# A change to a kernel

A Trainium2 kernel in raw Bass. Each change is traced through the code before it is run; then its result is given, and at the end why.

## The inputs

From the reference program:

~~~python
D_MODEL = 1024
BATCH = 1
SEQ = 512
DEPTH = 1
DEC_BATCH = 8
DEC_SEQ = 4
PAST_LEN = 2048
PAGE_SIZE = 128
HEAD_DIM = 64
ROT_DIM = HEAD_DIM // 4
ROPE_THETA = 500000.0
H_A = 8
KV_A = 2
H_IDX = 8
D_IDX = 64
TOPK_IDX = 256
QBLK_A = 128
H_B = 8
MOBA_BLOCK = 256
TOPK_BLK = 3
QBLK_B = 32
N_GROUPS = 4
EXPERTS_PER_GROUP = 8
N_EXPERTS = N_GROUPS * EXPERTS_PER_GROUP
TOPK_EXPERT = 2
D_EXPERT = 256
MOE_BLK = 128
RMS_EPS = 1e-6
MIX_SPLIT = (H_A * HEAD_DIM, KV_A * HEAD_DIM, KV_A * HEAD_DIM, H_IDX * D_IDX, D_IDX, H_IDX,
             H_B * HEAD_DIM, H_B * HEAD_DIM, H_B * HEAD_DIM, D_MODEL, D_MODEL)
D_IN = sum(MIX_SPLIT)
kernel_name = 'dsa_moba_gated_hier_moe_step'
_drawn_inputs = setup_inputs
def setup_inputs(seed: int = 0) -> dict:
    key = jax.random.key(seed)
    ks = jax.random.split(key, 24)
    n_pages = PAST_LEN // PAGE_SIZE
    n_pool = (DEC_BATCH * n_pages * 5) // 4
    nrm = jax.random.normal
    f32 = jnp.float32
    page_table = jax.random.permutation(ks[7], n_pool)[:DEC_BATCH * n_pages].reshape(DEC_BATCH, n_pages).astype(jnp.int32)
    return {
        'x_prompt': nrm(ks[0], (BATCH, SEQ, D_MODEL), f32),
        'x_sample': nrm(ks[1], (DEC_BATCH, DEC_SEQ, D_MODEL), f32),
        'cache_k_a': nrm(ks[2], (DEPTH, n_pool, PAGE_SIZE, KV_A, HEAD_DIM), f32),
        'cache_v_a': nrm(ks[3], (DEPTH, n_pool, PAGE_SIZE, KV_A, HEAD_DIM), f32),
        'cache_k_idx': nrm(ks[4], (DEPTH, n_pool, PAGE_SIZE, D_IDX), f32),
        'cache_k_b': nrm(ks[5], (DEPTH, n_pool, PAGE_SIZE, H_B, HEAD_DIM), f32),
        'cache_v_b': nrm(ks[6], (DEPTH, n_pool, PAGE_SIZE, H_B, HEAD_DIM), f32),
        'page_table': page_table,
        'w_in': nrm(ks[8], (DEPTH, D_MODEL, D_IN), f32) * D_MODEL ** -0.5,
        'w_br_a': nrm(ks[9], (DEPTH, H_A * HEAD_DIM, D_MODEL), f32) * (H_A * HEAD_DIM) ** -0.5,
        'w_br_b': nrm(ks[10], (DEPTH, H_B * HEAD_DIM, D_MODEL), f32) * (H_B * HEAD_DIM) ** -0.5,
        'w_out': nrm(ks[11], (DEPTH, D_MODEL, D_MODEL), f32) * D_MODEL ** -0.5,
        'g_mix': 1.0 + 0.01 * nrm(ks[12], (DEPTH, D_MODEL), f32),
        'g_ffn': 1.0 + 0.01 * nrm(ks[13], (DEPTH, D_MODEL), f32),
        'w_grp': nrm(ks[14], (DEPTH, D_MODEL, N_GROUPS), f32) * D_MODEL ** -0.5,
        'b_grp': 0.01 * nrm(ks[15], (DEPTH, N_GROUPS), f32),
        'w_exp': nrm(ks[16], (DEPTH, D_MODEL, N_EXPERTS), f32) * D_MODEL ** -0.5,
        'b_exp': 0.01 * nrm(ks[17], (DEPTH, N_EXPERTS), f32),
        'w_e_gate': nrm(ks[18], (DEPTH, N_EXPERTS, D_MODEL, D_EXPERT), f32) * D_MODEL ** -0.5,
        'w_e_up': nrm(ks[19], (DEPTH, N_EXPERTS, D_MODEL, D_EXPERT), f32) * D_MODEL ** -0.5,
        'w_e_down': nrm(ks[20], (DEPTH, N_EXPERTS, D_EXPERT, D_MODEL), f32) * D_EXPERT ** -0.5,
        'g_final': 1.0 + 0.01 * nrm(ks[21], (D_MODEL,), f32),
    }
def setup_inputs(seed=0):
    import zlib
    import numpy as np
    out = dict(_drawn_inputs(seed))
    spreads = {}
    factors = {'b_grp': 27.272, 'b_exp': 4.233, 'g_final': 30.141, 'g_mix': 2.82, 'g_ffn': 3.025}
    for name, (base, spread) in spreads.items():
        noise = np.random.default_rng([zlib.crc32(name.encode()), seed]).standard_normal(out[name].shape)
        drawn = base * np.exp(spread * noise) if base else spread * noise
        out[name] = __import__('jax').numpy.asarray(drawn.astype(out[name].dtype))
    for name, factor in factors.items():
        out[name] = (out[name] * factor).astype(out[name].dtype)
    return out
~~~

## The kernel

This version passes the check below. Parts that the changes do not touch are left out, as marked.

~~~python
from contextlib import ExitStack
import numpy as np
import concourse.bass as bass
from concourse import mybir
F32 = mybir.dt.float32
F32R = mybir.dt.float32r
I32 = mybir.dt.int32
ALU = mybir.AluOpType
ACT = mybir.ActivationFunctionType
AX = mybir.AxisListType
P = 128
D = 1024
KD = D // P
SEQ = 512
TP = SEQ // P
NB, NQ = 8, 4
SR = NB * NQ
TT = TP + 1
# ... lines 19 to 22 left out
SLOT = 8
# ... lines 24 to 26 left out
NCK = PAST // (P * SLOT_B)
POOL = NB * NPG * 5 // 4
NR = 8
HD = 64
ROT = HD // 4
THETA = 500000.0
H = 8
PAIRS = H // 2
KVW = 2 * HD
QW = H * HD
# ... lines 37 to 41 left out
NG, EPG = 4, 8
NE = NG * EPG
# ... lines 44 to 46 left out
IDX_SCALE = H ** -0.5 * HD ** -0.5
# ... lines 48 to 62 left out
def rows_of(t):
    return P if t < TP else SR
def const_pack():
    cols, at = [], {}
    def put(name, a):
        full = np.zeros((P, a.shape[1]), np.float32)
        full[:a.shape[0]] = a
        at[name] = (sum(c.shape[1] for c in cols), a.shape[1])
        cols.append(full)
    i = np.arange(P)
    put("ident", np.eye(P))
# ... lines 74 to 81 left out
    both = [(own + 4 * NQ * g == np.arange(SR)[None, :]) * 1.0 for g in range(2)]
    head = row // NQ % H
    put("gathered", np.concatenate(both, axis=1))
    put("spread", np.tile(np.concatenate([x.T for x in both], axis=1), (P // SR, 1)))
# ... lines 86 to 88 left out
    put("gathered_j", np.concatenate([x * (head % 4 == j)[:, None] for j in range(4) for x in both], axis=1))
    put("head_of", (head[:, None] == np.arange(H)[None, :]) * 1.0)
    put("own_b", (head[:, None] == np.arange(QW)[None, :] // HD) * 1.0)
    put("own_a", (head[:, None] // 4 == np.arange(KVW)[None, :] // HD) * 1.0)
    put("before", (i[:, None] < i[None, :]) * 1.0)
    half = ROT // 2
    inv = np.float32(THETA) ** (-np.arange(half, dtype=np.float32) / np.float32(half))
    pos = np.concatenate([np.arange(SEQ), PAST + np.tile(np.arange(NQ), NB)])
    ang = (pos.astype(np.float32)[:, None] * inv.astype(np.float32)[None, :]).astype(np.float64)
# ... lines 98 to 105 left out
    for_rows = np.concatenate([np.where((x @ seen) > 0, 0.0, MASKED) for x in both], axis=1)
# ... lines 107 to 118 left out
    return np.concatenate(cols, axis=1), at
# ... lines 120 to 122 left out
        self.eng, self.sem, self.n = eng, sem, {}
# ... lines 124 to 134 left out
        sem = ready or self.sem
# ... lines 136 to 147 left out
def build(nc, a, o):
    with ExitStack() as ctx:
        def sb(name, shape, dt=F32):
            return ctx.enter_context(nc.sbuf_tensor(name, shape, dt))
# ... lines 152 to 159 left out
        s.va = sb("va", [SR, KVW])
        s.wi = sb("wi", [P, TT, H])
        s.bank = ctx.enter_context(nc.psum_tensor("bank", [P, 8, 512], F32))
        s.h2 = nc.dram_tensor("h2_rows", (NTOK, D), F32, kind="Internal").ap()
        s.y = nc.dram_tensor("expert_rows", (2 * NTOK, D), F32, kind="Internal").ap()
        s.logit = sb("logit", [P, TT, NG + NE])
        s.w12 = sb("w12", [P, 2, TT])
        s.xp = s.hT[:, :, :].rearrange("p k r -> p (k r)")[:, 0:TP * D].rearrange("p (t d) -> p t d", d=D)
        with ExitStack() as attn:
# ... lines 169 to 173 left out
            with ExitStack() as samp:
# ... lines 175 to 178 left out
                s.kbS, s.vbS = ss("kbS", [P, PAIRS, SR]), ss("vbS", [SR, QW])
                s.ring = ss("ring", [P, NR, SLOT_B * QW])
                with nc.cleanup_on_exit():
                    s.arrived = [nc.alloc_semaphore(f"sm_in{r}") for r in range(NR)]
                    with ExitStack() as qkv:
                        def sq(name, shape, dt=F32):
                            return qkv.enter_context(nc.sbuf_tensor(name, shape, dt))
# ... lines 186 to 193 stand in the diff
                            prompt(nc, s, a)
                    with nc.cleanup_on_exit():
                        sample(nc, s, a)
            s.wo, s.uT = sa("w_o", [P, KD, D]), sa("uT", [P, KD, NTOK])
            s.xs = sa("x_sample", [SR, D])
# ... lines 199 to 214 left out
def sample_sets():
    b, a = [(g, c) for g in range(2) for c in range(NCK)], [(g, f) for g in range(2) for f in range(2)]
    return [(kind, *at) for kind, sets in (("b", b), ("a", a), ("vb", b), ("va", a)) for at in sets]
UNITS = [(*at, u) for at in sample_sets() for u in range(4)]
# ... lines 219 to 222 left out
def gather_unit(pool, s, a, n):
    kind, g, c, u = UNITS[n]
    b = 4 * g + u
    e, wide = (SLOT_B, SLOT_B * QW) if kind in ("b", "vb") else (SLOT, SLOT * KVW)
    index = s.rows_b[:, b * NCK + c:b * NCK + c + 1] if kind in ("b", "vb") else s.rows[:, 2 * b + c:2 * b + c + 1]
    cache = a[("cache_v_" if kind[0] == "v" else "cache_k_") + kind[-1]][0]
    r, _ = place_of(n)
    pool.indirect_dma_start(s.ring[:, r, 0:wide], None, cache.rearrange("g (p e) h d -> (g p) (e h d)", e=e),
                            bass.IndirectOffsetOnAxis(index, 0)).then_inc(s.arrived[r], 16)
def project(nc, s, a, o):
    w_in = a["w_in"][0].rearrange("(k p) n -> p k n", p=P)
    GROUPS = ["kv", "qi", "qa", "kb", "qb", "vb"]
    COLS = {"kv": [(C_KA, 2 * KVW), (C_KI, HD + H)], "qi": [(C_QI, QW)], "qa": [(C_QA, QW)],
            "kb": [(C_KB, QW)], "qb": [(C_QB, QW)], "vb": [(C_VB, QW)]}
    WID = {g: sum(w for _, w in COLS[g]) for g in GROUPS}
    ITEMS = [(g, t) for g in GROUPS for t in range(TT)]
    NNAT = 3
    KI0 = 2 * KVW
# ... lines 241 to 244 left out
    with ExitStack() as ctx:
        def sb(name, shape, dt=F32):
            return ctx.enter_context(nc.sbuf_tensor(name, shape, dt))
        def sem(name):
            return nc.alloc_semaphore(name)
# ... lines 250 to 260 left out
        rt = sb("rt", [P, 2, H, ROT])
# ... lines 262 to 270 left out
        w_used = sem("pj_w_used")
        one_ready, ss_ready, mean_ready, root_ready = (sem("pj_" + n) for n in ("one", "square", "mean", "root"))
        h_ready, hT_done, hT_kept = sem("pj_h_ready"), sem("pj_hT_done"), sem("pj_hT_kept")
        proj_done, nat_ready = sem("pj_proj_done"), sem("pj_nat_ready")
        rot_ready, tr_done, tr_kept = sem("pj_rot_ready"), sem("pj_tr_done"), sem("pj_tr_kept")
# ... lines 276 to 282 stand in the diff
        natural = [n for n, (g, t) in enumerate(ITEMS) if g != "vb"]
        order = {n: i for i, n in enumerate(natural)}
        def n_chunks(g):
            return 3 if g == "kv" else 4
        def nat_stores(upto, ring):
            n = 0
            for i in range(ring, upto, NNAT):
                g, t = ITEMS[natural[i]]
                n += {"kv": 3, "kb": 1 if t < TP else 4}.get(g, 0)
            return 16 * n
        @block.sync
        def _(sp):
            def weights(gi):
                at = 0
                for c, n in COLS[GROUPS[gi]]:
                    sp.dma_start(w[:, gi % 2, :, at:at + n], w_in[:, :, c:c + n]).then_inc(w_in_s[gi % 2], 16)
                    at += n
            def tokens(t):
                sp.dma_start(x[:, t, :], a["x_prompt"][0, t * P:(t + 1) * P, :]).then_inc(x_in[t], 16)
            n_id = AT["ident"][1]
            tokens(0)
            sp.dma_start(s.consts[:, 0:n_id], a["consts"][:, 0:n_id]).then_inc(i_in, 16)
            sp.dma_start(gmix[:, :], a["g_mix"].to_broadcast([P, D])).then_inc(g_in, 16)
# ... lines 306 to 309 left out
            sp.dma_start(x[0:SR, TP, :], a["x_sample"].rearrange("b q d -> (b q) d")).then_inc(x_in[TP], 16)
            sp.dma_start(s.consts[:, n_id:], a["consts"][:, n_id:]).then_inc(c_in, 16)
            weights(1)
            sp.dma_start(table[:, :], a["page_table"].rearrange("b g -> (b g)").unsqueeze(0)
                         .to_broadcast([P, NB * NPG])).then_inc(table_in, 16)
            for gi in range(2, len(GROUPS)):
                sp.wait_ge(w_used, gi - 1)
                weights(gi)
            for n, (g, t) in enumerate(ITEMS):
                if g != "vb":
                    continue
# ... lines 321 to 327 stand in the diff
        def w_arrived(gi):
            return 16 * sum(len(COLS[GROUPS[k]]) for k in range(gi % 2, gi + 1, 2))
# ... lines 330 to 337 stand in the diff
                pool.wait_ge(rot_ready, order[n] + 1)
                i = order[n] % NNAT
                rows = slice(t * P, (t + 1) * P)
                if g == "kv" and t < TP:
                    pool.dma_start(o["k_a_p"][rows, :], nat[:, i, 0:KVW]).then_inc(stored[i], 16)
                    pool.dma_start(o["v_a_p"][rows, :], nat[:, i, KVW:2 * KVW]).then_inc(stored[i], 16)
                    pool.dma_start(o["k_idx_p"][rows, :], nat[:, i, KI0:KI0 + HD]).then_inc(stored[i], 16)
                elif g == "kv":
                    pool.dma_start(o["k_a_s"], nat[0:SR, i, 0:KVW]).then_inc(stored[i], 16)
                    pool.dma_start(o["v_a_s"], nat[SR:2 * SR, i, 0:KVW]).then_inc(stored[i], 16)
                    pool.dma_start(o["k_idx_s"], nat[2 * SR:3 * SR, i, 0:HD]).then_inc(stored[i], 16)
                elif t < TP:
                    pool.dma_start(o["k_b_p"][rows, :], nat[:, i, 0:QW]).then_inc(stored[i], 16)
# ... lines 351 to 357 left out
        def _(act):
# ... lines 359 to 361 left out
            def square(t):
# ... lines 363 to 366 left out
                nc.scalar.activation(junk[0:rows, :], x[0:rows, t, :], ACT.Square,
                                     accum_out=ss[0:rows, t:t + 1]).then_inc(ss_ready, 1)
# ... lines 369 to 372 left out
            def keep_hT(t):
                for c in range(2):
                    act.wait_ge(hT_done, 2 * t + c + 1)
                    nc.scalar.copy(s.hT[:, 4 * c:4 * c + 4, t * P:t * P + rows_of(t)],
                                   bank[:, 6 + c, :].rearrange("p (k r) -> p k r", k=4)[:, :, 0:rows_of(t)])\
                        .then_inc(hT_kept, 1)
            def keep_transposed(n):
                g, t = ITEMS[n]
# ... lines 381 to 383 left out
                if g == "kv":
                    at = P if t < TP else 2 * SR
                    nc.scalar.copy(s.kaT[:, c], tb[:, 0:rows_of(t)])
                    nc.scalar.copy(s.kiT[:, c], tb[:, at:at + rows_of(t)]).then_inc(tr_kept, 1)
                elif t < TP:
                    dst = {"qi": qiT, "qa": s.qaT, "qb": s.qbT, "kb": s.kbT}[g]
                    src = tb.rearrange("p (k r) -> p k r", k=4)
                    if g in ("qa", "qb"):
                        nc.scalar.mul(dst[:, :, c], src, SCALE).then_inc(tr_kept, 1)
                    else:
                        nc.scalar.copy(dst[:, :, c], src).then_inc(tr_kept, 1)
                else:
                    dst = {"qi": s.qiS, "qa": s.qaS, "qb": s.qbS, "kb": s.kbS}[g]
                    nc.scalar.copy(dst[:, :, :], tb[:, 0:P].rearrange("p (k r) -> p k r", k=4)).then_inc(tr_kept, 1)
            def keep_projected(n):
                g, t = ITEMS[n]
# ... lines 400 to 406 stand in the diff
                        last = nc.scalar.copy(s.vbS[:, c * P:(c + 1) * P], src[c * SR:(c + 1) * SR, 0:P])
                    last.then_inc(nat_ready, 1)
                    return
                i = order[n]
                if i >= NNAT:
# ... lines 412 to 415 left out
                if t < TP:
                    dst, src = dst[:, 0:WID[g]], src[:, 0:WID[g]]
                    if g == "qa":
                        dst = dst.rearrange("p (j a d) -> p a j d", a=2, d=HD)
                        src = src.rearrange("p (a j d) -> p a j d", a=2, d=HD)
                    nc.scalar.copy(dst, src).then_inc(nat_ready, 1)
                elif g == "kv":
                    nc.scalar.copy(dst[0:2 * SR, 0:P], src[0:2 * SR, 0:P])
                    nc.scalar.copy(dst[2 * SR:3 * SR, 0:HD + H], src[2 * SR:3 * SR, 0:HD + H]).then_inc(nat_ready, 1)
                else:
                    nc.scalar.copy(dst[:, 0:P], src[:, 0:P]).then_inc(nat_ready, 1)
# ... lines 427 to 438 left out
            for n in range(len(ITEMS)):
# ... lines 440 to 449 left out
            if len(ITEMS) - 1 in order:
                keep_transposed(len(ITEMS) - 1)
        @block.vector
        def _(dve):
            link = Chain(dve, chain_v)
            nc.vector.memset(ss[:, :], 1.0).then_inc(one_ready, 1)
            def normalised(t):
# ... lines 457 to 462 left out
                link(nc.vector.reciprocal(rr[0:rows, t:t + 1], ss[0:rows, t:t + 1]))
# ... lines 464 to 469 left out
            def rotate(b, part, nh, cos, sin):
# ... lines 471 to 473 left out
                cos = cos.unsqueeze(1).to_broadcast([n, nh, ROT])
                sin = sin.unsqueeze(1).to_broadcast([n, nh, ROT])
# ... lines 476 to 479 left out
                nc.vector.tensor_tensor(v[:, :, 0:hf], rc[:, :, 0:hf], rs[:, :, hf:ROT], ALU.subtract)
                return nc.vector.tensor_tensor(v[:, :, hf:ROT], rc[:, :, hf:ROT], rs[:, :, 0:hf], ALU.add)
            def prompt_rows(g, t, b):
                cos, sin = (const(s, n)[:, t * ROT:(t + 1) * ROT] for n in ("cos", "sin"))
                every = slice(0, P)
# ... lines 485 to 491 stand in the diff
                src = b[:, KI0:KI0 + HD].unsqueeze(1).to_broadcast([P, 2, HD])
                link(nc.vector.tensor_copy(b[:, 384:512].rearrange("p (a d) -> p a d", a=2), src), rot_ready)
            def sample_rows(g, b):
                cos, sin = const(s, "cos_s"), const(s, "sin_s")
# ... lines 496 to 500 left out
                link(nc.vector.tensor_scalar(s.wi[0:SR, TP, :], b[ki, HD:HD + H], IDX_SCALE, None, ALU.mult))
# ... lines 502 to 526 left out
            for n, (g, t) in enumerate(ITEMS):
# ... lines 528 to 531 left out
                if n in order:
                    dve.wait_ge(nat_ready, n + 1)
                    b = nat[:, order[n] % NNAT, :]
                    if t < TP:
# ... lines 536 to 540 left out
                if n >= ROUND0:
                    items = len(ITEMS) - ROUND0
# ... lines 543 to 545 left out
            for f, r, suffix, rows in ((tabf, rowf, "", s.rows), (tabf_b, rowf_b, "_b", s.rows_b)):
                n, hp = f.shape[1], f.shape[2]
                mine = const(s, "page_of" + suffix).unsqueeze(1).to_broadcast([P, n, hp])
# ... lines 549 to 555 left out
        def _(pe):
            pe.wait_ge(i_in, 16)
            ident = const(s, "ident")
            def turn_tokens(t):
                rows = rows_of(t)
                pe.wait_ge(h_ready, t + 1)
                for c in range(2):
                    if t >= 1:
                        pe.wait_ge(hT_kept, 2 * t + c - 1)
                    for k in range(4):
                        kk = 4 * c + k
                        last = nc.tensor.transpose(bank[:, 6 + c, k * P:k * P + rows],
                                                   h[0:rows, t % 2, kk * P:(kk + 1) * P], ident[0:rows, 0:rows])
                    last.then_inc(hT_done, 1)
            def transposes(n):
                g, t = ITEMS[n]
                i = order[n]
                pe.wait_ge(rot_ready, i + 1)
                if i >= 2:
                    pe.wait_ge(tr_kept, i - 1)
                b = nat[:, i % NNAT, :]
                out = bank[:, 4 + i % 2, :]
                if t == TP:
                    r = n_chunks(g) * SR
                    last = nc.tensor.transpose(out[:, 0:r], b[0:r, 0:P], ident[0:r, 0:r])
                elif g == "kv":
                    nc.tensor.transpose(out[:, 0:P], b[:, 0:P], ident)
                    last = nc.tensor.transpose(out[:, P:2 * P], b[:, 384:512], ident)
                else:
                    for j in range(PAIRS):
                        last = nc.tensor.transpose(out[:, j * P:(j + 1) * P], b[:, j * P:(j + 1) * P], ident)
                last.then_inc(tr_done, 1)
            def products(n):
                g, t = ITEMS[n]
                gi = GROUPS.index(g)
# ... lines 591 to 594 left out
                if n >= 4:
                    pe.wait_ge(nat_ready, n - 3)
                if t < TP:
# ... lines 598 to 615 left out
            def index_scores(q):
                t, j = IDX[q]
                if q == 0:
                    pe.wait_ge(tr_kept, order[ITEMS.index(("qi", TP - 1))] + 1)
# ... lines 620 to 628 left out
            for n in range(len(ITEMS)):
# ... lines 630 to 636 left out
            if len(ITEMS) - 1 in order:
                transposes(len(ITEMS) - 1)
def topk_round(link, scores, best):
    link(nc_max(link, best, scores))
    link(nc_replace(link, scores, best))
def nc_max(link, best, scores):
    return link.eng.max(best, scores)
# ... lines 644 to 651 stand in the diff
        def sem(name):
            return nc.alloc_semaphore(name)
# ... lines 654 to 660 stand in the diff
        on_ready, oT_done, oT_kept = sem("pr_on_ready"), sem("pr_oT_done"), sem("pr_oT_kept")
        chain_v = sem("pr_vector_chain")
        bank = s.bank
        block = ctx.enter_context(nc.Block())
# ... lines 665 to 670 stand in the diff
            for k in range(NIDX):
                for u in range(4):
                    b, f = 4 * (k // 2) + u, k % 2
                    pool.wait_ge(exp_done, 2 * (4 * k + u + 1))
                    pool.indirect_dma_start(s.ring[:, k, u * SLOT * HD:(u + 1) * SLOT * HD], None, keys,
                                            bass.IndirectOffsetOnAxis(s.rows[:, 2 * b + f:2 * b + f + 1], 0))\
                        .then_inc(s.arrived[k], 16)
            for n in range(NR - NIDX):
                pool.wait_ge(exp_done, 2 * (4 * NIDX + 3 * n + 2))
                gather_unit(pool, s, a, n)
        @block.tensor
        def _(pe):
            ident = const(s, "ident")
            def scores(m):
                _, kind, t, j = ITEMS[m]
                if m >= 2:
                    pe.wait_ge(exp_done, 2 * (m - 1))
                for half in range(2):
                    r = slice(half * HD, half * HD + HD)
                    qT = s.qaT if kind == "a" else s.qbT
                    kT = s.kaT[r, 0:width(t)] if kind == "a" else s.kbT[r, j, 0:width(t)]
                    last = nc.tensor.matmul(bank[:, 2 * (m % 2) + half, 0:width(t)], qT[r, j, t * P:(t + 1) * P], kT,
# ... lines 693 to 704 stand in the diff
                                                   prob[:, m % 3, half, c * P:(c + 1) * P], ident)
                last.then_inc(tr_done, 1)
# ... lines 707 to 724 stand in the diff
            for m in range(n + 3):
                if m < n:
                    scores(m)
                if 1 <= m < n + 1:
# ... lines 729 to 746 stand in the diff
                if m >= 2:
                    act.wait_ge(weighed, m - 1)
                nc.scalar.copy(probT[:, m % 2, :, 0:width(t)], bank[:, 4:6, 0:width(t)]).then_inc(tr_kept, 1)
            def keep_out(g):
                kind, t = GROUPS[g]
                act.wait_ge(oT_done, g + 1)
                nc.scalar.copy((s.oaT if kind == "a" else s.obT)[:, :, t * P:(t + 1) * P],
                               bank[:, 4, :].rearrange("p (j r) -> p j r", j=PAIRS)).then_inc(oT_kept, 1)
            for m in range(n + 3):
                if m < n:
# ... lines 757 to 764 stand in the diff
            def tops(m):
                _, kind, t, _ = ITEMS[m]
                dve.wait_ge(qk_done, m + 1)
                two = bank[:, 2 * (m % 2):2 * (m % 2) + 2, :]
                if kind == "a" and t > 0:
                    w, bias = slice(0, width(t)), s.score[:, t, 0:width(t)]
                else:
                    w, bias = slice(t * P, (t + 1) * P), const(s, "causal")
                bias = bias.unsqueeze(1).to_broadcast([P, 2, w.stop - w.start])
                link(nc.vector.tensor_tensor(two[:, :, w], two[:, :, w], bias, ALU.add))
                if m >= 4:
                    dve.wait_ge(exp_done, 2 * (m - 3))
# ... lines 777 to 795 stand in the diff
    HALF = P * SLOT
    STEPS = [("i", g, f, 0) for g in range(G) for f in range(2)]
    NI = len(STEPS)
    STEPS = [(step,) * 4 for step in STEPS]
    parts = [("b", g, c, j) for g in range(G) for c in range(NCK) for j in range(PAIRS)]
# ... lines 801 to 810 left out
    with ExitStack() as ctx:
        def sb(name, shape, dt=F32):
            return ctx.enter_context(nc.sbuf_tensor(name, shape, dt))
        def sem(name):
            return nc.alloc_semaphore(name)
# ... lines 816 to 821 left out
        wrow = sb("wrow", [P, G, H])
# ... lines 823 to 830 left out
        ntop = sb("ntop_s", [P, 4])
        total = sb("total_s", [P, 4])
        inv = sb("inv_s", [P, 4])
# ... lines 834 to 836 left out
        o = {"b": sb("o_b", [P, G, QW]), "a": sb("o_a", [P, G, KVW])}
# ... lines 838 to 845 left out
        top_done, exp_done, norm_done = sem("sm_top_done"), sem("sm_exp_done"), sem("sm_norm_done")
# ... lines 847 to 849 left out
        bank = s.bank
# ... lines 851 to 854 left out
        def halves(n, h):
            return sum(at <= (n, h) for at in HALVES)
        def last_b(r):
            return NI + PAIRS * (r + 1) + 2
        def pv_before(m):
            return sum(NSET[x] + 1 for x, _ in SOFT[:m])
        def unit_at(kind, g, c, u):
            if kind == "i":
                return 2 * g + c, 64
            return place_of(UNITS.index((kind, g, c, u)))
# ... lines 865 to 874 left out
        def _(pool):
            for n in range(NR - NIDX, len(UNITS)):
                if n < NR:
                    pool.wait_ge(tr_done, 2 * (n - NR + NIDX) + 2)
                else:
                    k0, g0, c0, u0 = UNITS[n - NR]
                    if k0 in "ba":
                        last = max(x for x, st in enumerate(STEPS) if st[u0] and st[u0][0:3] == (k0, g0, c0))
                        pool.wait_ge(tr_done, halves(last, u0 // 2))
                    else:
                        pool.wait_ge(pv_done, pv_before(SOFT.index((k0[1], g0))) + c0 + 1)
                gather_unit(pool, s, a, n)
        @block.tensor
        def _(pe):
            ident = const(s, "ident")
            def turn(n):
                for h in range(2):
# ... lines 892 to 895 left out
                    for u in (2 * h, 2 * h + 1):
                        if not STEPS[n][u]:
                            continue
                        kind, g, c, part = STEPS[n][u]
                        slot, landed = unit_at(kind, g, c, u)
                        if part == 0:
                            pe.wait_ge(arrived[slot], landed)
                        for e in range(4):
                            at = {"b": e * QW + part * P, "a": (4 * part + e) * P, "i": u * SLOT * HD + e * P}[kind]
                            last = nc.tensor.transpose(bank[:, u, e * P:(e + 1) * P], ring[:, slot, at:at + P], ident)
                    last.then_inc(tr_done, 1)
            def scores(n):
                pe.wait_ge(kT_kept, halves(n, 1))
                for u in range(4):
                    if not STEPS[n][u]:
                        continue
                    kind, g, c, part = STEPS[n][u]
                    if kind == "i":
# ... lines 914 to 919 left out
                    elif kind == "b":
# ... lines 921 to 938 left out
            def queries():
                for g in range(G):
                    last = nc.tensor.matmul(bank[:, XB[1], g * H:(g + 1) * H],
                                            const(s, "spread", SR)[:, g * P:(g + 1) * P],
                                            s.wi[0:SR, TP, :], start=True, stop=True)
# ... lines 944 to 968 left out
                nc.tensor.matmul(bank[:, XB[0], 0:1], const(s, "earlier"), counts[:, 1:2], start=False, stop=True)\
# ... lines 970 to 980 left out
            def turn_rows(m, turned):
                x, g = SOFT[m]
                pe.wait_ge(norm_done, m + 1)
                for h in range(2):
# ... lines 985 to 988 left out
                    for k in range(8):
                        at = (8 * h + k) * P
                        last = nc.tensor.transpose(bank[:, 2 * h + k // 4, k % 4 * P:(k % 4 + 1) * P],
                                                   lg[x][:, g, at:at + P], ident)
                    last.then_inc(pT_done, 1)
                pe.wait_ge(pT_kept, 3 * m + 1)
                nc.tensor.transpose(bank[0:SR, 0, 0:P], lg[x][:, g, PAST:COLS], ident).then_inc(pT_done, 1)
            def weigh(m, c):
                x, g = SOFT[m]
                w = QW if x == "b" else KVW
# ... lines 999 to 1056 left out
            for x in "ba":
# ... lines 1058 to 1069 left out
        def _(act):
            def exps(m):
                x, g = SOFT[m]
                act.wait_ge(top_done, m + 1)
                nc.scalar.activation(lg[x][:, g, :], lg[x][:, g, :], ACT.Exp, bias=ntop[:, m:m + 1], scale=SCALE,
                                     accum_out=total[:, m:m + 1]).then_inc(exp_done, 1)
            def keep_a(n):
# ... lines 1077 to 1081 left out
                nc.scalar.copy(lg["a"][:, g, f * HALF + e * 512:f * HALF + e * 512 + 512], bank[:, 6 + r % 2, :])\
                    .then_inc(a_kept, 1)
            def keep_b(r):
                g, c = r // NCK, r % NCK
                act.wait_ge(qk_done, last_b(r) + 1)
                nc.scalar.copy(lg["b"][:, g, c * 512:(c + 1) * 512], bank[:, 6 + r % 2, :]).then_inc(b_kept, 1)
            def keep_turned(m):
# ... lines 1089 to 1092 left out
                for h in range(2):
                    act.wait_ge(pT_done, 3 * m + h + 1)
                    nc.scalar.copy(probT[m][:, 8 * h:8 * h + 8, :].rearrange("p (b e) n -> p b (e n)", b=2),
                                   bank[:, 2 * h:2 * h + 2, :]).then_inc(pT_kept, 1)
                act.wait_ge(pT_done, 3 * m + 3)
                nc.scalar.copy(newT[:, m % 2, :], bank[0:SR, 0, 0:P]).then_inc(pT_kept, 1)
            for n in range(NS):
                if n >= 2:
                    act.wait_ge(qk_done, n - 1)
                for h in range(2):
                    if (n, h) in HALVES:
# ... lines 1104 to 1106 left out
                        nc.scalar.copy(kT[:, n % 2, u, :], bank[:, u, :]).then_inc(kT_kept, 1)
# ... lines 1108 to 1112 left out
                if n - 1 == NI:
                    act.wait_ge(row_done, 1)
                    for dst in (work, seg):
                        nc.scalar.copy(dst[:, 0:512], bank[:, XB[0], :]).then_inc(row_kept, 1)
# ... lines 1117 to 1127 left out
        def _(dve):
# ... lines 1129 to 1142 left out
            hm = const(s, "head_of").unsqueeze(1).to_broadcast([P, G, H])
            link(nc.vector.tensor_tensor(wrow[:, :, :], bank[:, XB[1], 0:G * H].rearrange("p (g h) -> p g h", h=H),
# ... lines 1145 to 1147 left out
            for half in range(2):
                for odd in range(2):
                    dst = q_i[half * HD:(half + 1) * HD, :, :].rearrange("p b (j a q) -> p a b j q", a=2, q=NQ)
                    src = s.qiS[odd * HD:(odd + 1) * HD, :, :].rearrange("p j (b q) -> p b j q", q=NQ)
                    link(nc.vector.tensor_copy(dst[:, odd, :, :, :], src), q_ready if half and odd else None)
# ... lines 1153 to 1160 left out
            for n in range(NI):
                _, g, f, _ = STEPS[n][0]
                dve.wait_ge(qk_done, n + 1)
                for half in range(2):
                    at = f * HALF + half * 512
                    link(nc.vector.tensor_scalar(lg["i"][:, g, at:at + 512], bank[:, 6 + half, :], 0.0, top[:, g:g + 1],
# ... lines 1167 to 1200 left out
            def mask(m):
# ... lines 1202 to 1232 left out
                link(nc.vector.tensor_scalar(ntop[:, m:m + 1], top[:, m:m + 1], -SCALE, None, ALU.mult), top_done)
            def normalise(m):
                x, g = SOFT[m]
                dve.wait_ge(exp_done, m + 1)
                link(nc.vector.reciprocal(inv[:, m:m + 1], total[:, m:m + 1]))
                link(nc.vector.tensor_scalar(lg[x][:, g, :], lg[x][:, g, :], inv[:, m:m + 1], None, ALU.mult), norm_done)
            def outputs(m):
                x, g = SOFT[m]
                w = QW if x == "b" else KVW
# ... lines 1242 to 1251 left out
            normalise(0)
# ... lines 1253 to 1255 left out
            normalise(1)
# ... lines 1257 to 1259 left out
            normalise(2)
            normalise(3)
# ... lines 1262 to 1267 left out
def merge(nc, s, a):
    w_in = a["w_in"][0].rearrange("(k p) n -> p k n", p=P)
    NCH = D // P
    HALF = NTOK // 2
    with ExitStack() as ctx:
        def sb(name, shape, dt=F32):
            return ctx.enter_context(nc.sbuf_tensor(name, shape, dt))
        def sem(name):
            return nc.alloc_semaphore(name)
# ... lines 1277 to 1292 left out
        bank = s.bank
# ... lines 1294 to 1324 left out
        def _(pe):
            for j in range(NCH):
                for i in ORDER[j]:
# ... lines 1328 to 1339 left out
                    for half in range(2):
                        rows = slice(half * HALF, (half + 1) * HALF)
                        out = bank[:, 2 * i + half, 0:HALF]
                        for k in range(KD if i < 2 else PAIRS):
# ... lines 1344 to 1354 left out
                            for c, (l, m) in enumerate(((w_hi, hi), (w_hi, lo), (w_lo, hi))):
# ... lines 1356 to 1359 left out
        def _(act):
            for j in range(NCH):
                if j >= 2:
                    act.wait_ge(u_ready, j - 1)
                for i in range(2):
                    act.wait_ge(prod_done, 4 * j + ORDER[j].index(i) + 1)
# ... lines 1366 to 1368 left out
        def _(dve):
# ... lines 1370 to 1380 left out
            for j in range(NCH):
                if j + 1 < NCH:
                    split_gates(j + 1)
                for i in (0, 1):
                    dve.wait_ge(prod_done, 4 * j + ORDER[j].index(i + 2) + 1)
# ... lines 1386 to 1392 left out
def project_out(nc, s, a):
    with ExitStack() as ctx:
        def sb(name, shape, dt=F32):
            return ctx.enter_context(nc.sbuf_tensor(name, shape, dt))
        def sem(name):
            return nc.alloc_semaphore(name)
# ... lines 1399 to 1413 left out
        bank = s.bank
        @block.sync
        def _(sp):
            sp.dma_start(gf[:, :], a["g_ffn"].to_broadcast([P, D])).then_inc(gf_in, 16)
# ... lines 1418 to 1475 left out
        def _(act):
# ... lines 1477 to 1485 left out
            def keep_logits(t):
                rows = rows_of(t)
                act.wait_ge(log_done, t + 1)
                nc.scalar.copy(s.logit[0:rows, t, :], bank[0:rows, 6 + t % 2, 0:NG + NE]).then_inc(log_kept, 1)
            for t in range(TT):
# ... lines 1491 to 1494 left out
                nc.scalar.activation(junk[0:rows, :], residual_row(s, t), ACT.Square,
                                     accum_out=ss[0:rows, t:t + 1]).then_inc(sq_ready, 1)
# ... lines 1497 to 1532 left out
NGU, NWD = 3, 2
LAST = NE // 2 - 1
KF = DE // P
def gate_up_at(s, p):
    at = p % NGU
# ... lines 1538 to 1556 left out
def experts(nc, s, a):
    PAIR = 2 * BLK
    with ExitStack() as ctx:
        def sb(name, shape, dt=F32):
            return ctx.enter_context(nc.sbuf_tensor(name, shape, dt))
        def sem(name):
            return nc.alloc_semaphore(name)
        bias = sb("router_bias", [P, NG + NE])
# ... lines 1565 to 1573 left out
        both = sb("rt_both", [P, TT, NE])
# ... lines 1575 to 1615 left out
        bank = s.bank
# ... lines 1617 to 1619 left out
        def _(sp):
            sp.dma_start(bias[:, 0:NG], a["b_grp"].to_broadcast([P, NG])).then_inc(bias_in, 16)
            sp.dma_start(bias[:, NG:], a["b_exp"].to_broadcast([P, NE])).then_inc(bias_in, 16)
# ... lines 1623 to 1641 left out
            sp.dma_start(s.g_last, a["g_final"].to_broadcast([P, D])).then_inc(s.g_last_in, 16)
# ... lines 1643 to 1684 left out
            nc.tensor.matmul(bank[:, 0, 0:TT * NE], const(s, "before"), flat, start=True, stop=True)
# ... lines 1686 to 1740 left out
        def _(act):
            act.wait_ge(gsub_ready, 1)
            nc.scalar.activation(gex[:, :, :], gex[:, :, :], ACT.Exp).then_inc(gexp_ready, 1)
            act.wait_ge(gsub_ready, 2)
            nc.scalar.activation(ratio[:, :], ratio[:, :], ACT.Exp).then_inc(gexp_ready, 1)
# ... lines 1746 to 1888 left out
def combine(nc, s, a, o):
    with ExitStack() as ctx:
        def sb(name, shape, dt=F32):
            return ctx.enter_context(nc.sbuf_tensor(name, shape, dt))
        def sem(name):
            return nc.alloc_semaphore(name)
# ... lines 1895 to 1917 left out
        def _(act):
            for t in range(TT):
                act.dma_start(*y_rows(1, t)).then_inc(y_in[1][t], 16)
            for t in range(TT):
# ... lines 1922 to 1925 left out
                nc.scalar.activation(junk[0:rows, :], residual_row(s, t)[0:rows, :], ACT.Square,
                                     accum_out=ss[0:rows, t:t + 1]).then_inc(sq_ready, 1)
# ... lines 1928 to 1991 left out
~~~

## The check

Each version is built for the chip and then run in the instruction-level simulator with its race detector on. The run must end, and the outputs must be finite and agree with the reference within bounds. A version can fail by a data race, a semaphore race, a deadlock, NaN or inf, wrong values, a read of memory that it has not written, or a refusal by the build. The simulator fills memory that was never written with NaN and refuses most reads of bytes that still belong to an earlier tile. The race detector takes semaphore waits and drains, with what follows from them, as order. Queue order serves between TensorE's matmuls and transposes, except in the row-tile case below; on another engine it does not order a compute instruction's write after an earlier compute instruction's read, whatever the distance. It also counts as data races, when nothing orders them, two engines on one PSUM bank and 32-partition quadrant, reads included; two matmuls from different row tiles of one tiling mode into one bank and quadrant; and two Pool instructions in which different Q7 cores both read or both write the same 16 partitions, the cores being counted from each operand's start partition. A wait on an engine's compute instruction covers its earlier compute instructions. Most reads of SBUF or PSUM bytes last written under another tensor's name are refused, padding included.

## Change 1, to the kernel above

~~~diff
--- before.py
+++ after.py
@@ -186,8 +186,8 @@
                         s.qaT = sq("qaT", [P, PAIRS, SEQ])
                         s.qbT = sq("qbT", [P, PAIRS, SEQ])
                         s.kbT = sq("kbT", [P, PAIRS, SEQ])
-                        s.vb1 = sq("vb1", [P, TP, H, HD + 1])
-                        s.va1 = sq("va1", [P, TP, 2, HD + 1])
+                        s.vbP = sq("vbP", [P, TP, H, HD])
+                        s.vaP = sq("vaP", [P, TP, 2, HD])
                         s.score = sq("score", [P, TP, SEQ])
                         with nc.cleanup_on_exit():
                             project(nc, s, a, o)
@@ -276,7 +276,6 @@
         stored = [sem(f"pj_stored{i}") for i in range(NNAT)]
         vb_stored = sem("pj_vb_stored")
         idx_done, relu_done, acc_done = sem("pj_idx_done"), sem("pj_relu_done"), sem("pj_acc_done")
-        v1_ready = sem("pj_v1_ready")
         chain_v = sem("pj_vector_chain")
         block = ctx.enter_context(nc.Block())
         bank = s.bank
@@ -321,7 +320,7 @@
                 sp.wait_ge(nat_ready, n + 1)
                 if t < TP:
                     sp.dma_start(o["v_b_p"][t * P:(t + 1) * P, :].rearrange("t (h d) -> t h d", d=HD),
-                                 s.vb1[:, t, :, 0:HD]).then_inc(vb_stored, 16)
+                                 s.vbP[:, t, :, :]).then_inc(vb_stored, 16)
                 else:
                     sp.dma_start(o["v_b_s"], s.vbS[:, :]).then_inc(vb_stored, 16)
             sp.wait_ge(vb_stored, 16 * TT)
@@ -330,8 +329,6 @@
         @block.gpsimd
         def _(pool):
             nc.gpsimd.memset(s.ones[:, :], 1.0)
-            nc.gpsimd.memset(s.vb1[:, :, :, HD:HD + 1], 1.0)
-            nc.gpsimd.memset(s.va1[:, :, :, HD:HD + 1], 1.0)
             for n, (g, t) in enumerate(ITEMS):
                 if g not in ("kv", "kb"):
                     continue
@@ -400,7 +397,7 @@
                 act.wait_ge(proj_done, n + 1)
                 src = bank[:, n % 4, :]
                 if g == "vb" and t < TP:
-                    nc.scalar.copy(s.vb1[:, t, :, 0:HD], src.rearrange("p (h d) -> p h d", d=HD)).then_inc(nat_ready, 1)
+                    nc.scalar.copy(s.vbP[:, t, :, :], src.rearrange("p (h d) -> p h d", d=HD)).then_inc(nat_ready, 1)
                     return
                 if g == "vb":
                     for c in range(4):
@@ -485,7 +482,7 @@
                 if g != "kv":
                     link(rotate(b, every, H, cos, sin), rot_ready)
                     return
-                link(nc.vector.tensor_copy(s.va1[:, t, :, 0:HD], b[:, KVW:2 * KVW].rearrange("p (a d) -> p a d", d=HD)))
+                link(nc.vector.tensor_copy(s.vaP[:, t, :, :], b[:, KVW:2 * KVW].rearrange("p (a d) -> p a d", d=HD)))
                 link(nc.vector.tensor_scalar(s.wi[:, t, :], b[:, KI0 + HD:KI0 + HD + H], IDX_SCALE, None, ALU.mult))
                 link(rotate(b[:, 0:KVW], every, 2, cos, sin))
                 link(rotate(b[:, KI0:KI0 + HD], every, 1, cos, sin))
@@ -644,8 +641,9 @@
 def nc_replace(link, scores, best):
     return link.eng.match_replace(scores, best, scores, PICKED)
 def prompt(nc, s, a):
-    GROUPS = [(kind, t) for t in (3, 2, 1, 0) for kind in "ba"]
-    ITEMS = [(g, kind, t, j) for g, (kind, t) in enumerate(GROUPS) for j in range(PAIRS)]
+    GROUPS = [(kind, t) for both in ((3, 0), (2, 1)) for kind in "ba" for t in both]
+    ITEMS = [(2 * i + q, *GROUPS[2 * i + q], j) for i in range(len(GROUPS) // 2) for j in range(PAIRS) for q in range(2)]
+    ENDS = [max(m for m, item in enumerate(ITEMS) if item[0] == g) for g in range(len(GROUPS))]
     with ExitStack() as ctx:
         def sb(name, shape, dt=F32):
             return ctx.enter_context(nc.sbuf_tensor(name, shape, dt))
@@ -654,7 +652,7 @@
         prob = sb("prob", [P, 3, 2, SEQ])
         probT = sb("probT", [P, 2, 2, SEQ])
         ntop = sb("ntop", [P, 4, 2])
-        inv = sb("inv", [P, 2, PAIRS])
+        sums, inv = sb("sums", [P, 4, 2, PAIRS]), sb("inv", [P, 2, PAIRS])
         on = sb("on", [P, 2, QW])
         qk_done, top_done, exp_done = sem("pr_qk_done"), sem("pr_top_done"), sem("pr_exp_done")
         tr_done, tr_kept, weighed = sem("pr_tr_done"), sem("pr_tr_kept"), sem("pr_weighed")
@@ -665,6 +663,8 @@
         n = len(ITEMS)
         def width(t):
             return (t + 1) * P
+        def ended(m):
+            return sum(end + 3 <= m for end in ENDS)
         @block.gpsimd
         def _(pool):
             keys = a["cache_k_idx"][0].rearrange("g (p e) d -> (g p) (e d)", e=SLOT)
@@ -693,12 +693,12 @@
                                             start=True, stop=True)
                 last.then_inc(qk_done, 1)
             def turn(m):
-                g, _, t, j = ITEMS[m]
+                t = ITEMS[m][2]
                 pe.wait_ge(exp_done, 2 * (m + 1))
                 if m >= 1:
                     pe.wait_ge(tr_kept, m)
-                if g >= 1:
-                    pe.wait_ge(oT_kept, g - 1 if j < 2 else g)
+                if ended(m):
+                    pe.wait_ge(oT_kept, ended(m))
                 for half in range(2):
                     for c in range(t + 1):
                         last = nc.tensor.transpose(bank[:, 4 + half, c * P:(c + 1) * P],
@@ -707,18 +707,19 @@
             def weigh(m):
                 g, kind, t, j = ITEMS[m]
                 pe.wait_ge(tr_kept, m + 1)
-                if j == 0 and g >= 1:
-                    pe.wait_ge(on_ready, g)
+                if j == 0 and g >= 2:
+                    pe.wait_ge(on_ready, g - 1)
                 for half in range(2):
                     for c in range(t + 1):
-                        v = s.va1[:, c, half, :] if kind == "a" else s.vb1[:, c, 2 * j + half, :]
-                        last = nc.tensor.matmul(bank[:, 6 + half, j * (HD + 1):(j + 1) * (HD + 1)],
+                        v = s.vaP[:, c, half, :] if kind == "a" else s.vbP[:, c, 2 * j + half, :]
+                        at = (g % 2 * PAIRS + j) * HD
+                        last = nc.tensor.matmul(bank[:, 6 + half, at:at + HD],
                                                 probT[:, m % 2, half, c * P:(c + 1) * P], v,
                                                 start=(c == 0), stop=(c == t))
                 last.then_inc(weighed, 1)
             def turn_out(g):
                 pe.wait_ge(on_ready, g + 1)
-                pe.wait_ge(tr_kept, min(PAIRS * (g + 1) + 2, n))
+                pe.wait_ge(tr_kept, min(ENDS[g] + 3, n))
                 for j in range(PAIRS):
                     last = nc.tensor.transpose(bank[:, 4, j * P:(j + 1) * P], on[:, g % 2, j * P:(j + 1) * P], ident)
                 last.then_inc(oT_done, 1)
@@ -729,18 +730,19 @@
                     turn(m - 1)
                 if 2 <= m < n + 2:
                     weigh(m - 2)
-                if m >= PAIRS + 2 and (m - 2) % PAIRS == 0:
-                    turn_out((m - 2) // PAIRS - 1)
+                if m - 3 in ENDS:
+                    turn_out(ENDS.index(m - 3))
         @block.scalar
         def _(act):
             def exps(m):
-                _, _, t, _ = ITEMS[m]
+                g, _, t, j = ITEMS[m]
                 for half in range(2):
                     act.wait_ge(top_done, m + 1)
                     if m >= 3:
                         act.wait_ge(tr_done, m - 2)
                     nc.scalar.activation(prob[:, m % 3, half, 0:width(t)], bank[:, 2 * (m % 2) + half, 0:width(t)],
-                                         ACT.Exp, bias=ntop[:, m % 4, half:half + 1]).then_inc(exp_done, 1)
+                                         ACT.Exp, bias=ntop[:, m % 4, half:half + 1],
+                                         accum_out=sums[:, g % 4, half, j:j + 1]).then_inc(exp_done, 1)
             def keep_turned(m):
                 _, _, t, _ = ITEMS[m]
                 act.wait_ge(tr_done, m + 1)
@@ -757,8 +759,8 @@
                     exps(m)
                 if 1 <= m < n + 1:
                     keep_turned(m - 1)
-                if m >= PAIRS + 2 and (m - 2) % PAIRS == 0:
-                    keep_out((m - 2) // PAIRS - 1)
+                if m - 3 in ENDS:
+                    keep_out(ENDS.index(m - 3))
         @block.vector
         def _(dve):
             link = Chain(dve, chain_v)
@@ -777,19 +779,20 @@
                 nc.vector.reduce_max(ntop[:, m % 4, :], two[:, :, 0:width(t)], AX.X, negate=True).then_inc(top_done, 1)
             def normalise(g):
                 kind, t = GROUPS[g]
-                dve.wait_ge(weighed, PAIRS * (g + 1))
+                dve.wait_ge(exp_done, 2 * (ENDS[g] + 1))
+                link(nc.vector.reciprocal(inv[:, :, :], sums[:, g % 4, :, :]))
+                dve.wait_ge(weighed, ENDS[g] + 1)
                 if g >= 2:
                     dve.wait_ge(oT_done, g - 1)
-                o = bank[:, 6:8, 0:PAIRS * (HD + 1)].rearrange("p a (j d) -> p a j d", d=HD + 1)
-                link(nc.vector.reciprocal(inv[:, :, :], o[:, :, :, HD]))
-                nc.vector.tensor_tensor(on[:, g % 2, :].rearrange("p (j a d) -> p a j d", a=2, d=HD), o[:, :, :, 0:HD],
+                o = bank[:, 6:8, g % 2 * QW // 2:(g % 2 + 1) * QW // 2].rearrange("p a (j d) -> p a j d", d=HD)
+                nc.vector.tensor_tensor(on[:, g % 2, :].rearrange("p (j a d) -> p a j d", a=2, d=HD), o,
                                         inv[:, :, :].unsqueeze(3).to_broadcast([P, 2, PAIRS, HD]), ALU.mult)\
                     .then_inc(on_ready, 1)
             for m in range(n + 2):
                 if m < n:
                     tops(m)
-                if m >= PAIRS + 1 and (m - 1) % PAIRS == 0:
-                    normalise((m - 1) // PAIRS - 1)
+                if m - 2 in ENDS:
+                    normalise(ENDS.index(m - 2))
 def sample(nc, s, a):
     COLS = PAST + SR
     G = NB // 4
~~~

### Trace

1. The diff, in its order.
 - `vb1`/`va1` become `vbP`/`vaP`; the last dimension drops from 65 to 64.
 - The semaphore `v1_ready` is removed.
 - The `v_b_p` store reads `s.vbP`.
 - Two GpSimd memsets of the ones columns go.
 - The ScalarE copy writes `s.vbP`; the VectorE copy writes `s.vaP`.
 - `GROUPS`/`ITEMS` are reordered so that two groups interleave; `ENDS` is added.
 - `sums` [P,4,2,4] is added.
 - `ended(m)` is added and `turn` waits on it.
 - `weigh` places group g in half g%2 of banks 6 and 7 and waits `on_ready` at g-1.
 - `turn_out`/`keep_out` are triggered from `ENDS`.
 - `exps` gains `accum_out`.
 - `normalise` reads `sums` and half a bank pair.

2. The tables. `GROUPS` is b3, b0, a3, a0, b2, b1, a2, a1. Item m = 8i+2j+q belongs to g = 2i+q. `ENDS` = [6, 7, 14, 15, 22, 23, 30, 31], and n = 32. The item order starts g0, g1, g0, g1 and so on; item 6 is (g0, j=3), item 7 is (g1, j=3), item 8 is (g2, j=0).

3. Are `vbP` and `vaP` written before use? The ScalarE copy fills `s.vbP[:, t, :, :]` for every t below TP and the VectorE copy fills `s.vaP[:, t, :, :]`. All 64 columns are covered, and no reader in the diff asks for column 64. The removed memsets carried no increment, so no wait goes with them. The store keeps its `nat_ready` wait. This closes.

4. Shapes in PSUM. `at = (g % 2 * PAIRS + j) * HD` runs from 0 to 448, and 448+64 = 512 fits one bank. In `normalise`, g%2 = 1 selects 256:512, which is 4 x 64. `start=(c == 0)` clears bits over the whole bank, but each item's chain finishes inside one `weigh`, so no open chain is cut, and the clearing leaves data alone. The shapes hold.

5. `sums` ordering. `normalise(0)` waits `exp_done` >= 2*(6+1) = 14, which covers items 0 to 6 and so all four j of g0. Slot 0 is reused by g4, first at item 16; `exps(16)` waits `top_done` 17, and `tops(16)` follows `normalise(0)` on VectorE. Every entry of `sums[:, g % 4]` is written, one [P,1] column per half and j. This closes. `inv` is rewritten by `normalise(1)`; the `link` in `tops(9)` lies between, and the body of `Chain` is left out, so that ordering is not decided here.

6. Can the loops deadlock? VectorE at m=8 runs `tops(8)`, then `normalise(0)`, which needs `weighed` 7. PE at m=8 issues `scores(8)` (exp_done 14), `turn(7)` (exp_done 16) and `weigh(6)`. `exps(7)` needs `top_done` 8, already given. At m=9 VectorE needs `weighed` 8; PE issues `scores(9)`, `turn(8)` (exp_done 18, which needs `top_done` 9 from `tops(8)`) and `weigh(7)`. Then `turn_out(0)` needs `on_ready` 1 and `tr_kept` 9, and `keep_turned(8)` precedes `keep_out(0)` on ScalarE. `turn(9)` has `ended(9)` = 1 and waits `oT_kept` 1, after `turn_out(0)`. No cycle appears.

7. What keeps PE out of banks 6 and 7 while VectorE reads them? `normalise(0)` waits `weighed` >= 7 (`ENDS[0] + 1`), then `oT_done` only for g >= 2, and its `tensor_tensor` reads `bank[:, 6:8, 0:256]` over all partitions. The next PE write is `weigh(7)`: g=1, j=3, columns 448:512 of banks 6 and 7. Its waits are `tr_kept` 8 and, because j is not 0, nothing on `on_ready`. Before it on PE stand `scores(9)` (exp_done 16) and `turn(8)` (exp_done 18, tr_kept 8). `exp_done` 18 follows `top_done` 9, which `tops(8)` raises before `normalise(0)` starts. So nothing makes `weigh(7)` follow that read.
 From the other side, `normalise(0)` waits only `weighed` 7, which is `weigh(6)`; `weigh(7)` raises 8. So neither order is fixed.
 The columns are disjoint, but the bank and all four quadrants are the same. The Trainium skill's PSUM page says that a TensorE write and a VectorE read on one bank and quadrant collide even at disjoint columns, and the guard must go by bank and quadrant, not address. The split into halves does not help.

8. The same for the odd group. `normalise(1)` reads columns 256:512 after `weighed` 8. `weigh(8)` has g=2, j=0 and waits `on_ready` >= 1, which `normalise(0)` gives; it does not need 2. Thus `weigh(8)` and `weigh(9)` write banks 6 and 7 (`weigh(9)`, g=3, waits 2; `weigh(8)` does not) unordered with the read of `normalise(1)`. The pattern recurs for every pair of groups. The old kernel held the next group's first `weigh` until `on_ready` g, which kept the two engines apart.

9. The tail of bank 4. `turn_out(6)` is issued at m=33 and `turn_out(7)` at m=34. `turn` runs only for m < 33, so no `turn` with its `oT_kept` wait stands between. `turn_out(7)` waits `on_ready` 8 and `tr_kept` 32. `normalise(7)` needs `weighed` 32, `exp_done` 64 and `oT_done` 6, none of which follow `keep_out(6)`. So PE writes bank 4 unordered with the ScalarE read in `keep_out(6)`. For the earlier pairs, `turn(9)`, `turn(17)` and `turn(25)` supply the wait (1, 3, 5).

10. Weighing. Buffer contents, shapes and progress hold. Two sets of unordered PSUM accesses remain: banks 6 and 7 from `normalise(0)` against `weigh(7)` onward, and bank 4 at the end. The first is met in the first pair of groups and is unordered on every schedule, so the race detector should report it before any value is compared. The forecast is a data race on a PSUM bank.

Verdict before the run: it fails with a data race (chance of passing: 3 in 100).

### Result

The version failed with a data race.

~~~text
PsumBankConflict: PSUM bank conflict (core 0): PE WRITE(bank) and the earlier DVE READ(bank) both use PSUM bank 6, partitions 0-31, and nothing orders them: the earlier instruction is DVE instruction #307 and engine PE is only synchronized with DVE instructions through #305.
Prior Instruction I-2606 : DVE TensorTensor wait:S[pr_weighed]>=7 out=[dt.float32@on_set:[[1024, 128], [64, 2], [128, 4], [1, 64]]] in=[dt.float32@bank_set+3072:[[4096, 128], [512, 2], [1, 256]], dt.float32@inv_set:[[8, 128], [1, 8], [0, 64]]] op=AluOpType.mult  update:S[pr_on_ready]++1
Current Instruction I-1814 :  PE Matmult wait:S[pr_tr_kept]>=8 out=[dt.float32@bank_set+3520:[[4096, 128], [1, 64]]] in=[dt.float32@vbP_set+384:[[2048, 128], [1, 64]], dt.float32@probT_set+1024:[[2048, 128], [1, 128]]] start_tensor_calc=True stop_tensor_calc=True tile_size=(128, 128) tile_position=(0, 0) 
~~~

## Trying a fix

Step 7 found it: DVE #307 is the `tensor_tensor` of `normalise(0)` (`pr_weighed` 7), the PE write is `weigh(7)` (`pr_tr_kept` 8, offset 3520), both on bank 6. The patch also closes steps 8 and 9, and `inv` between `normalise(6)` and `normalise(7)`.

~~~diff
--- before.py
+++ after.py
@@ -708,6 +708,7 @@
                 g, kind, t, j = ITEMS[m]
                 pe.wait_ge(tr_kept, m + 1)
-                if j == 0 and g >= 2:
-                    pe.wait_ge(on_ready, g - 1)
+                over = sum(end < m for end in ENDS)
+                if over:
+                    pe.wait_ge(on_ready, over)
                 for half in range(2):
                     for c in range(t + 1):
@@ -721,4 +722,6 @@
                 pe.wait_ge(on_ready, g + 1)
                 pe.wait_ge(tr_kept, min(ENDS[g] + 3, n))
+                if g >= 1:
+                    pe.wait_ge(oT_kept, g)
                 for j in range(PAIRS):
                     last = nc.tensor.transpose(bank[:, 4, j * P:(j + 1) * P], on[:, g % 2, j * P:(j + 1) * P], ident)
@@ -781,4 +784,6 @@
                 kind, t = GROUPS[g]
                 dve.wait_ge(exp_done, 2 * (ENDS[g] + 1))
+                if g >= 1:
+                    dve.wait_ge(on_ready, g)
                 link(nc.vector.reciprocal(inv[:, :, :], sums[:, g % 4, :, :]))
                 dve.wait_ge(weighed, ENDS[g] + 1)
~~~

`weigh(7)` now follows `on_ready` 1 and `weigh(8)` follows 2, likewise for every pair. `turn_out(7)` follows `keep_out(6)`, and each reciprocal follows the previous read of `inv`. The new risk is a deadlock: `normalise(0)` needs `weighed` 7 and `tops(8)`, both fed before `weigh(7)`; `normalise(1)` needs `weighed` 8 and `tops(9)`, both fed before `weigh(8)`. No cycle appears. A fault in left-out lines remains possible, but a pass is likely. Chance of passing: 90 in 100.

The patched version passed the check.

The pass confirms the cause; the patched version was not run on a chip. The patch cures the fault: PE now waits until a finished group has been read before it writes banks 6 and 7. It keeps the interleaving but gives up weighing the other group during that read; a bank per group would allow it. The waits on `oT_kept` and in `normalise` were not tested alone.

## Why change 1 failed

The guard for PSUM goes by bank and 32-partition quadrant, reads included, not by address; the check and the Trainium skill's PSUM page agree on it. Before the change, one group was weighed at a time, and the `on_ready` wait in its first `weigh` covered all its later ones.

A chip is at risk too: the page reports PSUM_COLLISION and wrong data for a TensorE write overlapping a VectorE read, even at disjoint columns.

The trace in hindsight. Step 7 decided it, with the right pair and the right waits.

Step 8 is false in two places. The first is "`weigh(8)` and `weigh(9)` write banks 6 and 7 ... unordered with the read of `normalise(1)`". `weigh(9)` is g=3, j=0 and waits `on_ready` 2, which `normalise(1)` raises, so only `weigh(8)` is unordered. The second is "The pattern recurs for every pair of groups": the odd case does not recur in the last pair, because no `weigh` follows `normalise(7)`.

Step 9 recounts correctly: `turn_out(7)` could write bank 4 during `keep_out(6)`. No run shows that race, since the failing run stopped earlier. The patched version makes `turn_out(7)` wait `oT_kept` 7.

Step 5 left the reuse of `inv` open on the omitted `Chain` body, looking at `tops(9)`. At the tail no `tops` stands between `normalise(6)` and `normalise(7)`. The result does not show whether the check would have reported it; the patched version waits `on_ready` before the reciprocal.

To carry over. When a change lets two engines use PSUM in a new order, as by interleaving two accumulating groups, check that no access of one engine shares a bank and quadrant with an access of the other, reads included, unless waits or drains order them; separate columns of the bank do not count.
